# A change to a kernel

A Trainium2 kernel in raw Bass. Each change is traced through the code before it is run; then its result is given, and at the end why.

## The inputs

From the reference program:

~~~python
D_MODEL = 1024
BATCH = 1
SEQ = 128
DEPTH = 2
DEC_BATCH = 1
DEC_SEQ = 512
PAST_LEN = 256
GRID_W = 64
N_HEADS_A = 4
HEAD_DIM_A = 64
A_QK = N_HEADS_A * HEAD_DIM_A
A_V = N_HEADS_A * 2 * HEAD_DIM_A
D_INNER_B = D_MODEL // 2
HEAD_DIM_B = 64
N_HEADS_B = D_INNER_B // HEAD_DIM_B
N_GROUPS_B = 2
D_STATE = 128
D_CONV = 5
CONV_DIM_B = D_INNER_B + 2 * N_GROUPS_B * D_STATE
CHUNK = 128
W_IN0 = 4 * A_QK + A_V + D_INNER_B + CONV_DIM_B + 2 * N_HEADS_B
POOL_WINDOWS = (2, 4, 8, 16)
N_POOL_GROUPS = 4
POOL_GROUP_DIM = D_MODEL // N_POOL_GROUPS
D_FF = 4 * D_MODEL
N_MOD = 6
ROPE_BASE = 10000.0
LN_EPS = 1e-5
ALPHA = (2 * DEPTH) ** 0.25
BETA = (8 * DEPTH) ** -0.25
kernel_name = "diffattn_ssd_pool_prefix_dit_step"
~~~

The reference program's inputs, by name, type and shape:

~~~text
x_prompt: float32 [1, 128, 1024]
x_sample: float32 [1, 512, 1024]
cache_k_l0: float32 [1, 256, 2, 4, 64]
cache_v_l0: float32 [1, 256, 4, 128]
state_ssm_l0: float32 [1, 2, 8, 64, 128]
c: float32 [1, 1024]
c_ctx: float32 [1024]
w_mod_l0: float32 [1024, 6144]
b_mod_l0: float32 [6144]
w_in_l0: float32 [1024, 3088]
conv_w_l0: float32 [5, 1024]
conv_b_l0: float32 [1024]
a_log_l0: float32 [2, 8]
dt_bias_l0: float32 [2, 8]
d_skip_l0: float32 [8]
ssm_norm_w_l0: float32 [512]
lam_q1_l0: float32 [64]
lam_k1_l0: float32 [64]
lam_q2_l0: float32 [64]
lam_k2_l0: float32 [64]
subln_w_l0: float32 [128]
w_out_l0: float32 [1024, 1024]
ln1_g_l0: float32 [1024]
ln1_b_l0: float32 [1024]
w_up_l0: float32 [1024, 4096]
w_down_l0: float32 [4096, 1024]
ln2_g_l0: float32 [1024]
ln2_b_l0: float32 [1024]
w_mod_l1: float32 [1024, 6144]
b_mod_l1: float32 [6144]
w_in_l1: float32 [1024, 1024]
pool_w_l1: float32 [4, 256, 256]
pool_scale_l1: float32 [1024]
w_out_l1: float32 [1024, 1024]
ln1_g_l1: float32 [1024]
ln1_b_l1: float32 [1024]
w_up_l1: float32 [1024, 4096]
w_down_l1: float32 [4096, 1024]
ln2_g_l1: float32 [1024]
ln2_b_l1: float32 [1024]
~~~

## The kernel

This version passes the check below. Parts that the changes do not touch are left out, as marked.

~~~python
import math
from contextlib import ExitStack
import numpy as np
import concourse.bass as bass
from concourse import mybir
F32 = mybir.dt.float32
F32R = mybir.dt.float32r
ALU = mybir.AluOpType
ACT = mybir.ActivationFunctionType
AX = mybir.AxisListType
P = 128
D = 1024
KT = D // P
# ... lines 14 to 18 left out
BW = 256
BLK = KT * BW
# ... lines 21 to 42 left out
def shape_tables():
# ... lines 44 to 60 left out
    for g, w in enumerate(POOL_W):
        for pos, _, n in SEG:
            tt = np.arange(n)
            lo, hi = np.clip(tt - w // 2, 0, n), np.clip(tt + w - w // 2, 0, n)
            icnt[g, pos:pos + n] = np.float32(w) / (hi - lo).astype(np.float32)
    return (np.ascontiguousarray(head), np.ascontiguousarray(ssd),
            np.ascontiguousarray(rope.astype(np.float32)), icnt)
def weight_stream():
    s = []
    for q in range(4):
        s += [("mod", 0, q), ("mod", 0, 4 + q)]
        if q < 2:
            s += [("in", 0, C_XBC + BW * q)]
    s += [("in", 0, C_XBC + BW * j) for j in (2, 3)]
    s += [("in", 0, c) for c in (C_V, C_V + BW, 0, BW, 2 * BW)]
    mods = [(0, b) for b in list(range(8, 12)) + list(range(12, 20))]
    mods += [(1, b) for b in list(range(0, 8)) + list(range(12, 20))] + [(0, b) for b in range(20, 24)]
    for c, n in ((3 * BW, 2), (C_Z, 3), (C_Z + BW, 2)):
# ... lines 79 to 81 left out
    for layer in range(2):
        if layer == 1:
            s += [("mod", 1, 8), ("in", 1, 0), ("mod", 1, 9)] + [("in", 1, BW * j) for j in range(1, 4)] + [("pool", 1, 0)]
# ... lines 85 to 95 left out
def build(nc, A, O):
    S = weight_stream()
    NS = len(S)
# ... lines 99 to 109 left out
    w_k = [k for k in range(NS) if S[k][0] != "mod"]
    W_OUT = [w_ord[next(k for k in range(NS) if S[k][:2] == ("out", l))] for l in range(2)]
# ... lines 112 to 116 left out
    with ctx:
# ... lines 118 to 151 left out
        modrow = at("modrow", 203.6875, [P, 3, BW])
# ... lines 153 to 237 left out
        ps = ctx.enter_context(nc.psum_tensor("ps", [P, 8 * 512], F32))
        def bank(b, lo=0, hi=512):
            return ps[:, b * 512 + lo:b * 512 + hi]
# ... lines 241 to 244 left out
        mod_main, mod_row, mod_tr, mod_out = sem("mod_main"), sem("mod_row"), sem("mod_tr"), sem("mod_out")
# ... lines 246 to 287 left out
        acc_ok = sem("acc_ok")
# ... lines 289 to 297 left out
        u_mm, u_ev, pl_f, pl_hi, pl_lo, px_mm, px_f, px_hi, px_lo = (sem(n) for n in
            ("u_mm", "u_ev", "pl_f", "pl_hi", "pl_lo", "px_mm", "px_f", "px_hi", "px_lo"))
# ... lines 300 to 302 left out
        (x_prompt, x_sample, cache_k, cache_v, state_ssm, c_in, c_ctx) = (
            A[n] for n in ("x_prompt", "x_sample", "cache_k_l0", "cache_v_l0", "state_ssm_l0", "c", "c_ctx"))
        y_prompt, y_sample, new_k, new_v, new_ssm = O
        LAST = [(0, 0), (0, 1), (1, 0), (1, 1), (0, 2), (1, 2), (0, 3), (0, 4), (1, 3), (1, 4)]
        OUT_BANK = [4, 5, 6, 7, 3]
        TURN = (((0, 1), (2, 4), (0, 1), (5, 6), (7, 4)), ((0, 1), (2, 3), (0, 1), (4, 5), (6, 7)))
        TURN_AT = ((1, 2), (1, 2), (1, 2))
        LAST_BANK = [6, 4, 7, 5, 6, 7, 4, 5, 6, 7]
        LAST_FREE = [67, 69, 68, 70, 71, 73, 72, 74, 75, 76]
        FIRST = [(n, hf) for hf in range(2) for n in range(4)]
        def mlp_steps(eng):
            seq = [("up", 0), ("up", 1)]
            for c in range(NCHUNK - 1):
                seq += [("up", 2 * c + 2), ("up", 2 * c + 3), ("down", 2 * c), ("down", 2 * c + 1)]
            seq += [("down", 2 * NCHUNK - 2), ("down", 2 * NCHUNK - 1)]
            for kind, n in seq[2:PRE]:
                yield kind, n, None
            with eng.Fori(0, 2) as i:
                for kind, n in seq[PRE:PRE + BODY]:
                    yield kind, n, i
            for kind, n in seq[PRE + 2 * BODY:-2]:
                yield kind, n, None
        SITES = 32
        M_TAIL = 8 + SITES
# ... lines 327 to 333 stand in the diff
                return ATT_SLOT[k]
            if k in OUT_SLOT:
                return OUT_SLOT[k]
            return k % RING0 if k < FIRST_K else k % 2
        def raw_block(k):
            if k >= FIRST_K and raw_slot(k) == 2:
                return raw_pool[:] if k in OUT_SLOT else raw_att[:]
            if k in ATT_SLOT and raw_slot(k) > 2:
                return raw_split[raw_slot(k) - 3][:]
            if k in OUT_SLOT and raw_slot(k) > 2:
                return raw_gate[raw_slot(k) - 3][:]
            return raw[:, raw_slot(k), :] if raw_slot(k) < 2 else raw_more[:, raw_slot(k) - 2, :]
        def raw_before(k):
            same = [j for j in range(k) if raw_slot(j) == raw_slot(k)]
            return same[-1] if same else -1
        def raw_ready(eng, k, i=None):
            v_ = 16 * sum(raw_slot(j) == raw_slot(k) for j in range(k + 1))
            eng.wait_ge(raw_ld[raw_slot(k)], v_ if i is None else i * 64 + v_)
        def lin(v_, per, i):
            return v_ if i is None else i * per + v_
        K_UP = [next(k for k in range(NS) if S[k][:2] == ("up", l)) for l in range(2)]
        def read_by_pe(w):
            kind, layer, i = S[w_k[w]]
            if kind == "in":
# ... lines 358 to 360 left out
            if kind == "out":
                return out_mm, OUTS * layer + (5, 10, 10 + LAST.index((0, 4)) + 1, 20)[w - W_OUT[layer]], 0
# ... lines 363 to 366 left out
            if i >= 14:
                return dn_mm, DOWNS * layer + 70 + LAST.index((i - 14, 4)) + 1, 0
            return dn_mm, DOWNS * layer + 5 * i + 5, 20
        PRE, BODY = 10, 8
        NPROD, NCOMB = 7, 7
        SU, NS_UP, CONV_UP = 4, 12, 8
        OUTS, UPS, DOWNS = 4 * NT, CONV_UP + NS_UP * NPROD, 16 * NT
        PAR = [w % 2 for w in W_UP]
        PIECES = ((0,), (1, 2), (3,), (4,), (5,), (6,))
        def strassen(w):
            kind, _, n = S[w_k[w]]
            return kind == "up" and n >= SU
        def ring(w):
            kind, layer, _ = S[w_k[w]]
# ... lines 381 to 383 left out
            if w in W_OUT:
# ... lines 385 to 389 left out
        for w in range(nw):
            FREE.append([])
            for g, its in enumerate(ring(w)):
                need = {}
                for pos in its:
# ... lines 395 to 397 left out
                    if strassen(pw):
                        _, layer, n = S[w_k[pw]]
# ... lines 400 to 410 left out
        def at_ring(buf, its, cols=None):
            lo = its[0] % 4 * 512
            return buf[:, its[0] // 4, lo:lo + 512 * len(its)]
        def piece(w, g):
            k = w_k[w]
            r = raw_block(k)
            if not strassen(w):
                n = BLK // len(ring(w))
                return r[:, g * n:(g + 1) * n]
            r = r.rearrange("p (k n) -> p k n", n=BW)
            if g in (1, 4):
                return sb[:, 0:2, :] if g == 1 else sb[:, 2, :]
            return (r[:, 0:4, 0:P], None, r[:, 0:4, P:BW], r[:, 4:8, 0:P], None, r[:, 4:8, P:BW])[g]
        def ring_piece(buf, w, g):
            ap = at_ring(buf, ring(w)[g])
            if strassen(w) and g != 4:
                return ap.rearrange("p (k n) -> p k n", n=512 if g == 1 else P)
            return ap
        def sums_of(layer, u):
            return 4 * (NS_UP * layer + u - SU)
        SKIP = 17
        M_MIX = 8
        GATE_SUM, GATE_TURN = (9, 14, 16, 18), (10, 15, 17, 19)
        AFTER_SUM, AFTER_TURN = M_MIX + 10 + 12, M_MIX + 10 + 14
        ROWS_OF_GATE = (M_MIX + 4, M_TAIL, M_TAIL + 4, M_TAIL + 8)
        ROWS_OF_VECS = M_TAIL - 4
        def rows_stored(eng, m):
            for n in range(3):
# ... lines 439 to 446 stand in the diff
            if j % 3 == 2:
                return A["gate_parts"][GATES.index((layer, j)), :, :, cols]
            return A["vec_parts"][VECS.index((layer, j // 3 * 3)), :, j % 3, :, cols]
        block = ctx.enter_context(nc.Block())
        @block.sync
        def _(sp):
            def load(k, i=None):
                if k == THIRD_K:
                    sp.wait_ge(ib_mm, 8 * NT)
                if k == POOL_K + 1:
# ... lines 457 to 463 stand in the diff
                    sp.wait_ge(mod_main, m_ord[j] + 1)
                elif j >= 0:
                    sp.wait_ge(lo_done, lin(OPS[w_ord[j] + 1], PER, i))
                kind, layer, n = S[k]
                if kind == "up":
                    c0 = n * BW if i is None else bass.ds(i * (4 * BW) + n * BW, BW)
                    src = A[f"w_up_l{layer}"][:, slice(c0, c0 + BW) if i is None else c0]
                elif kind == "down":
                    r0 = (n // 2) * CHUNK
                    rows = slice(r0, r0 + CHUNK) if i is None else bass.ds(i * (2 * CHUNK) + r0, CHUNK)
                    src = A[f"w_down_l{layer}"][rows, (n % 2) * 512:(n % 2) * 512 + 512]
                elif kind == "out":
                    src = A[f"w_out_l{layer}"][(n % 2) * 512:(n % 2) * 512 + 512, (n // 2) * 512:(n // 2) * 512 + 512]
                elif kind == "pool":
                    src = A["pool_w_l1"].rearrange("g k n -> (g k) n")
                elif kind == "mod":
                    src = A[f"w_mod_l{layer}"][:, n * BW:(n + 1) * BW]
                else:
                    src = A[f"w_{kind}_l{layer}"][:, n:n + BW]
                src = src.rearrange("(k p) n -> p k n", p=P)
                sp.dma_start(raw_block(k).rearrange("p (k n) -> p k n", n=src.shape[2]), src) \
                    .then_inc(raw_ld[raw_slot(k)], 16)
            sp.dma_start(head[:], A["t_head"]).then_inc(ld_head, 16)
            sp.dma_start(vec_rows[0:8, 0, :], A["c"].rearrange("a (k p) -> (a k) p", p=P)).then_inc(ld_vec, 16)
# ... lines 488 to 514 left out
        def _(pool):
# ... lines 516 to 529 left out
            pool.wait_ge(mod_main, M_MIX)
# ... lines 531 to 643 left out
            pool.wait_ge(mod_main, M_TAIL + 2)
# ... lines 645 to 660 left out
        def _(pe):
# ... lines 662 to 670 left out
            def half_still(out, w_of, a_of, hf, nk):
                for k in range(nk):
                    for still, part in ((0, 0), (0, 1), (1, 0)):
                        mm = pe.matmul(out, w_of(still, k), a_of(part, k, hf),
                                       start=(k == 0 and part == 0 and still == 0),
                                       stop=(k == nk - 1 and still == 1))
                return mm
            def tokens_still(out, a_of, w_of, nk, first=True, last=True):
                for k in range(nk):
                    for still, part in ((0, 0), (0, 1), (1, 0)):
                        mm = pe.matmul(out, a_of(still, k), w_of(part, k),
                                       start=(first and k == 0 and part == 0 and still == 0),
                                       stop=(last and k == nk - 1 and still == 1))
                return mm
            def w_cols(w, row, lo, n):
                return lambda part, k: WP[part][:, w % 2, k * row + lo:k * row + lo + n]
            def h_cols(buf, k0=0):
                return lambda part, k, hf: buf[part][:, k0 + k, hf * HALF:(hf + 1) * HALF]
            def h_tile(buf, t, k0=0):
                return lambda part, k: buf[part][:, k0 + k, t * P:(t + 1) * P]
            def mod_product(m):
                raw_ready(pe, mod_k[m])
                if m < M_MIX:
                    lo = 6 * 512
# ... lines 695 to 701 stand in the diff
                    if m == AFTER_TURN:
                        pe.wait_ge(gate_cp, 1)
                for k in range(KT):
                    g = k % 4
                    mm = pe.matmul(ps[32 * g:32 * g + 32, lo:lo + BW], cpad[:, k, :],
                                   raw_block(mod_k[m])[:, k * BW:(k + 1) * BW], start=(k < 4), stop=(k >= 4))
                mm.then_inc(mod_main, 1)
            def mod_turn(m):
                pe.wait_ge(mod_row, m + 1)
                if m >= 1:
                    pe.wait_ge(mod_out, m)
                for n in range(2):
                    mm = pe.transpose(bank(7, n * P, (n + 1) * P), modrow[:, m % 3, n * P:(n + 1) * P], ident)
                mm.then_inc(mod_tr, 1)
            def gate_sum(n, slot, b, lo):
                pe.wait_ge(gate_rows_ld, 16 * (n + 1))
                pe.matmul(bank(b, lo, lo + 16), sum_rows[slot][0:64], sum16[0:64], start=True, stop=True).then_inc(mod_tr, 1)
            def gate_turn(n, b, lo):
                pe.wait_ge(mod_out, M_MIX + n + 1)
                pe.transpose(ps[0:16, b * 512 + lo:b * 512 + lo + P], gateT[:], ident).then_inc(mod_tr, 1)
            pe.wait_ge(ld_head, 16)
            pe.wait_ge(ld_vec, 16 * 7)
            pe.transpose(bank(6, 0, 72), vec_rows[0:72, 0, :], ident[0:72, 0:72])
            pe.transpose(bank(6, 128, 224), vec_rows[0:96, 2, :], ident[0:96, 0:96]).then_inc(vec_tr, 1)
# ... lines 726 to 736 left out
            def conv_in(f, ks):
# ... lines 738 to 740 left out
                return weights_still((bank(b, 0, HALF), bank(b + 1, 0, HALF)), w_cols(f // 2, BW, (f % 2) * P, P),
                                     h_cols(HP), KT, ks)
            mod_product(0)
            mod_product(1)
            mod_turn(0)
            mod_turn(1)
            mod_product(2)
            mod_product(3)
# ... lines 749 to 752 left out
            mod_product(4)
            conv_in(0, (2, 3))
            mod_product(5)
# ... lines 756 to 758 left out
            mod_product(6)
            conv_in(2, (0, 1, 2, 3))
            mod_product(7)
# ... lines 762 to 771 left out
            pe.wait_ge(mod_row, M_MIX)
            pe.wait_ge(mod_out, M_MIX)
# ... lines 774 to 786 left out
            def project_in(g):
# ... lines 788 to 796 left out
                tokens_still(bank(4 + g % 2, 0, BW), h_tile(HP, t), w_cols(4 + ib, BW, 0, BW), KT).then_inc(ib_mm, 1)
# ... lines 798 to 816 left out
            def chunk_sums():
                pe.wait_ge(dt_ok, 1)
                pe.wait_ge(mask_ok, 1)
                pe.wait_ge(mod_out, M_MIX)
# ... lines 821 to 836 left out
            todo = [M_MIX]
            def site_product():
                if todo[0] < M_MIX + SITES:
                    mod_product(todo[0])
# ... lines 841 to 1025 left out
                    if a < NA + 2:
                        turn_y(2 * (a - NA) + 1)
            def turn(i, t):
                pe.wait_ge(ln_n, NT * i + t + 1)
                if t in (2, 4):
                    pe.wait_ge(ln_ma, NT * i + t // 2)
                if t == 1 and i != 1:
                    pe.wait_ge(gate_cp, i + 2)
                if t == 0 and i == 2:
                    pe.wait_ge(gate_cp, 3)
                if t == 3 and i == 1:
                    pe.wait_ge(mod_row, M_TAIL + 2)
                for f in range(KT):
                    mm = pe.transpose(bank(TURN[i % 2][t][f // 4], (f % 4) * P, (f % 4 + 1) * P), x[:, t, f * P:(f + 1) * P],
                                      ident)
                mm.then_inc(ln_tr, 1)
            def project_out(layer):
                half = (4, 0) if layer == 0 else (0, 4)
                if layer == 0:
                    turn_o(0)
                    turn_o(1)
                if layer == 0:
                    pe.wait_ge(mod_row, M_TAIL)
                    pe.wait_ge(gate_cp, 1)
                for j in range(2):
# ... lines 1051 to 1058 stand in the diff
                                pe.wait_ge(pt_ev, NA)
                                pe.wait_ge(my_lo, 5)
                                pe.wait_ge(o_ev, NT)
                        if layer == 0 and j == 1:
                            pe.wait_ge(mix_lo, t + 1)
                        if layer == 1 and (j, t) == (0, 2):
                            pe.wait_ge(mod_row, 48)
                        tokens_still(bank(OUT_BANK[t]), h_tile(HP, t, half[j]), w_cols(w, 512, 0, 512), 4, j == 0, j == 1) \
                            .then_inc(out_mm, 1)
# ... lines 1068 to 1073 stand in the diff
                if layer == 0:
                    pe.wait_ge(vec_rows_ld, 16 * 3)
                    for n in range(3):
                        pe.matmul(bank(2, 32 * n, 32 * n + 32), sum_rows[n][:], sum32, start=True, stop=True) \
                            .then_inc(mod_tr, 1)
                gate_sum(2 * layer + 1, (3, 1)[layer], 2, 96)
                for n, (j, t) in enumerate(LAST):
                    if n == 2:
                        gate_turn(2 * layer + 1, 2, 128)
                    w = W_OUT[layer] + 2 + j
                    if t == 0:
                        pe.wait_ge(lo_done, OPS[w + 1])
                    if j == 0:
                        pe.wait_ge(out_ev, 2 * NT * layer + t + 1)
                    tokens_still(bank(OUT_BANK[t]), h_tile(HP, t, half[j]), w_cols(w, 512, 0, 512), 4, j == 0, j == 1) \
                        .then_inc(out_mm, 1)
                    last_turns(2 * layer, n)
            def last_turns(i, n):
                if n == LAST.index((1, 2)):
                    turn(i, 0)
                if n == LAST.index((0, 3)):
                    turn(i, 1)
                if n == LAST.index((0, 4)):
                    turn(i, 2)
            def last_down(layer):
                for n, (j, t) in enumerate(LAST):
                    d = 14 + j
                    w = w_ord[S.index(("down", layer, d))]
                    if t == 0:
                        pe.wait_ge(lo_done, OPS[w + 1])
                    if n == 0:
                        pe.wait_ge(sq_lo, 4 * NCHUNK * layer + 4 * NCHUNK)
                    pe.wait_ge(acc_ok, DOWNS * layer + LAST_FREE[n])
                    tokens_still(bank(LAST_BANK[n]), h_tile(UP_, t, 4), w_cols(w, 512, 0, 512), 4).then_inc(dn_mm, 1)
# ... lines 1108 to 1115 stand in the diff
                    if f % 2 == 0:
                        pe.wait_ge(lo_done, OPS[w + f // 2 + 1])
                    if n == 0:
                        pe.wait_ge(ln_lo, NT * i + 3)
                    if n == 4:
                        pe.wait_ge(ln_lo, NT * i + 5)
                    half_still(bank(4 * hf + f, 0, HALF), w_cols(w + f // 2, BW, (f % 2) * P, P), h_cols(HP), hf, KT) \
                        .then_inc(half1 if hf else half0, 1)
                    if n == TURN_AT[i][0]:
                        turn(i, 3)
                    if n == TURN_AT[i][1]:
                        turn(i, 4)
            def product(b, w, item, moving):
                pos = (item + 4 * (S[w_k[w]][1] and PAR[1] or PAR[0])) % 8
                for k in range(4):
                    for still, part in ((0, 0), (0, 1), (1, 0)):
                        lo = pos % 4 * 512 + k * P
                        mm = pe.matmul(bank(b, 0, HALF), WP[still][:, pos // 4, lo:lo + P], moving(part, k),
                                       start=(k == 0 and still == 0 and part == 0), stop=(k == 3 and still == 1))
                return mm
            def h_part(k0, hf):
                return lambda part, k: HP[part][:, k0 + k, hf * HALF:(hf + 1) * HALF]
            def t_part(k0, hf, low):
                return lambda part, k: low[:, k, :] if part else thi[:, k0 + k, hf * HALF:(hf + 1) * HALF]
# ... lines 1140 to 1142 left out
            def up(layer, u, i=None):
                w = w_ord[S.index(("up", layer, u))]
                if u < SU:
                    pe.wait_ge(lo_done, OPS[w + 1])
                    for m in range(2):
# ... lines 1148 to 1150 left out
                        weights_still((bank(b, 0, HALF), bank(b + 1, 0, HALF)), w_cols(w, BW, m * P, P),
# ... lines 1152 to 1168 left out
            def down(layer, d, i=None):
# ... lines 1170 to 1173 left out
                for t in range(NT):
                    g = 5 * d + t
                    if g >= 4:
                        pe.wait_ge(acc_ok, DOWNS * layer + lin(g - 3, 20, i))
                    tokens_still(bank(4 + g % 4), h_tile(UP_, t, 4 * (c % 2)), w_cols(w, 512, 0, 512), 4) \
                        .then_inc(dn_mm, 1)
            def mlp(layer):
                first_units(2 * layer, W_UP[layer], half_mm, up_mm)
                for kind, n, i in mlp_steps(pe):
                    (up if kind == "up" else down)(layer, n, i)
                last_down(layer)
            project_out(0)
            mlp(0)
            first_units(1, W_IN1, half_mm, u_mm)
            for jb in range(2, 4):
                w = W_IN1 + jb
                pe.wait_ge(lo_done, OPS[w + 1])
                for m in range(2):
                    f = 2 * jb + m
                    pe.wait_ge(u_ev, 1 if f == 4 else f - 1)
                    b = 2 * (f % 2)
                    weights_still((bank(b, 0, HALF), bank(b + 1, 0, HALF)), w_cols(w, BW, m * P, P), h_cols(HP), KT) \
                        .then_inc(u_mm, 1)
            w = W_IN1 + 4
            pe.wait_ge(lo_done, OPS[w + 1])
            for f in range(KT):
# ... lines 1200 to 1215 stand in the diff
        def _(act):
            def split_hi(w, i=None, ops=None):
                _, layer, u = S[w_k[w]]
                raw_ready(act, w_k[w], i)
                for g in ops or range(len(ring(w))):
                    for s_, val, per in FREE[w][g]:
                        act.wait_ge(s_, lin(val, per, i))
                    if strassen(w) and g in (1, 2, 4):
# ... lines 1224 to 1231 stand in the diff
                    act.wait_ge(mod_tr, m - 2)
                act.activation(modrow[:, m % 3, :], ps[:, lo:lo + BW], ACT.Copy).then_inc(mod_row, 1)
            def store_rows(m):
                act.wait_ge(mod_row, m + 1)
                for c in range(2):
                    act.dma_start(stored_at(m)[:, c], modrow[c:128:32, m % 3, :]).then_inc(row_st[m % 3], 16)
            def copy_gate(n, b, lo):
                act.wait_ge(mod_tr, GATE_TURN[n])
                if n >= 1:
                    act.wait_ge(gate_out, 16 * n)
                act.activation(gate_row[0:16], ps[0:16, b * 512 + lo:b * 512 + lo + P], ACT.Copy).then_inc(gate_cp, 1)
            def store_gate(n):
                act.wait_ge(gate_cp, n + 1)
                act.dma_start(A["gate_sums"][n], gate_row[0:16]).then_inc(gate_out, 16)
            def six(b, cols):
                return ps[:, b * 512:b * 512 + cols]
            for t in range(NT):
                src = x_sample[0, t * P:(t + 1) * P, :] if t < LAT else x_prompt[0]
                act.dma_start(x[:, t, :], src).then_inc(x_ld[t], 16)
            for n, name in enumerate(("ln1_g_l0", "ln1_b_l0", "ln2_g_l0", "ln2_b_l0", "ln1_g_l1", "ln1_b_l1")):
                act.dma_start(vec_rows[8 * n:8 * n + 8, 1, :], A[name].rearrange("(k p) -> k p", p=P)).then_inc(ld_ln, 16)
            act.wait_ge(vec_cp, 1)
            act.activation(thc[:, 0, :], vecT[:, 0:16], ACT.Tanh, scale=0.5).then_inc(small_act, 1)
            act.wait_ge(lam_s, 2)
            act.activation(lexp, lsum, ACT.Exp).then_inc(small_act, 1)
# ... lines 1257 to 1260 left out
            for q in range(4):
                mod_rows(2 * q)
                mod_rows(2 * q + 1)
# ... lines 1264 to 1266 left out
                if q < 2:
                    split_hi(q)
# ... lines 1269 to 1278 left out
            for jb in range(4):
                for m in range(2):
# ... lines 1281 to 1290 left out
                    if m == 1 and jb < 3:
                        split_hi(jb + 2)
                    if f >= 1:
                        conv_tanh(f - 1)
            def evac_v(g):
                ib, t = g // NT, g % NT
                act.wait_ge(ib_mm, g + 1)
                act.activation(v[:, 2 + t, ib * BW:(ib + 1) * BW], bank(4 + g % 2, 0, BW), ACT.Copy).then_inc(v_ev, 1)
# ... lines 1299 to 1319 left out
            todo = [M_MIX, M_MIX]
            def site_rows():
                if todo[0] < M_MIX + SITES:
                    mod_rows(todo[0])
                    todo[0] += 1
            def site_store():
                if todo[1] < todo[0]:
                    store_rows(todo[1])
                    todo[1] += 1
            def tanh_z(g):
# ... lines 1330 to 1332 left out
                act.activation(zth[:, g % 2, :], bank(4 + g % 2, 0, BW), ACT.Tanh, scale=0.5).then_inc(ib_z, 1)
# ... lines 1334 to 1336 left out
            for g in range(2 * NT):
                if g % NT == 0:
                    split_hi(5 + g // NT)
# ... lines 1340 to 1355 left out
            for g in range(2 * NT, 4 * NT):
                if g % NT == 0:
                    split_hi(5 + g // NT)
# ... lines 1359 to 1367 left out
            for j in range(2 * NT):
# ... lines 1369 to 1374 left out
                if j in (2, 8):
                    split_hi(9 + j // 8)
# ... lines 1377 to 1381 left out
            for j in range(2 * NT + 1, 4 * NT):
# ... lines 1383 to 1388 left out
                if j == 13:
                    split_hi(11)
# ... lines 1391 to 1433 left out
            for a in range(NA + 5):
# ... lines 1435 to 1449 left out
                if SKIP - 4 <= a < SKIP:
                    split_hi(W_OUT[0], None, (a - SKIP + 4,))
# ... lines 1452 to 1470 left out
            def affine(i, t):
                if i == 2 and t == 0:
                    act.wait_ge(lo_done, OPS[W_OUT[1] + 4])
# ... lines 1474 to 1483 left out
            def last_norms(i, w):
# ... lines 1485 to 1489 left out
                split_hi(w)
                affine(i, 2)
                split_hi(w + 1)
                if i == 1:
                    mod_rows(M_TAIL)
                    mod_rows(M_TAIL + 1)
# ... lines 1496 to 1526 left out
            def high_u(layer, u, m, i=None):
                n, c = 2 * u + m, u // 2
                act.wait_ge(sq_f[layer], lin(32 * layer + n + 1, 8, i))
                if c >= 2:
                    act.wait_ge(dn_mm, DOWNS * layer + lin(10 * (c - 1), 20, i))
                act.activation(uhi[:, 4 * (c % 2) + n % 4, :], quad[u % 2][m], ACT.Copy).then_inc(sq_hi, 1)
            def mlp(layer):
                for n, (f, hf) in enumerate(FIRST):
                    first_relu(layer, f, hf)
                    if n == 5:
                        split_hi(W_UP[layer] + 2)
                late = False
                for kind, n, i in mlp_steps(act):
                    w = w_ord[S.index((kind, layer, n))]
                    if kind == "down":
                        split_hi(w + 1, i, (0, 1, 2) if strassen(w + 1) else None)
                        late = True
                        continue
                    if n < SU:
                        split_hi(w + 1)
# ... lines 1547 to 1552 left out
                    if late:
                        split_hi(w, i, (3, 4, 5))
                        late = False
                    first_quad(layer, n, i)
                    if strassen(w + 1):
                        split_hi(w + 1, i, (0, 1, 2, 3, 4))
                        high_u(layer, n, 0, i)
                        split_hi(w + 1, i, (5,))
                    else:
                        split_hi(w + 1, i)
                        high_u(layer, n, 0, i)
                    high_u(layer, n, 1, i)
                split_hi(w_ord[S.index(("down", layer, 15))])
            def pool_high(f):
                act.wait_ge(pl_f, f + 1)
                w2 = POOL_W[f // 2] // 2
                pos, t0, cnt = SEG[0]
                act.activation(uhi[:, f, t0:t0 + cnt], pb[:, f % 3, pos - w2:pos - w2 + cnt], ACT.Copy)
                pos, t0, cnt = SEG[1]
                act.activation(uhi[:, f, t0:t0 + cnt], pb[:, f % 3, pos - w2:pos - w2 + cnt], ACT.Copy).then_inc(pl_hi, 1)
            act.wait_ge(mod_main, M_TAIL)
            for j in range(1, 4):
                split_hi(W_OUT[0] + j)
# ... lines 1576 to 1580 left out
            store_rows(M_TAIL)
            store_rows(M_TAIL + 1)
            def evac_u(f, hf):
                if hf == 0:
                    if f < 4:
                        act.wait_ge(half_mm, 4 + f + 1)
                    else:
                        act.wait_ge(u_mm, f + 1)
                    if f == 0:
                        act.wait_ge(zeros, 4)
                    if f >= 2:
                        act.wait_ge(pl_f, f - 1)
                    act.activation(ub[:, f % 2, 8:8 + HALF], bank(f if f < 4 else 2 * (f % 2), 0, HALF), ACT.Copy)
                    return
                b = 4 + f if f < 4 else 2 * (f % 2) + 1
                act.wait_ge(u_mm, f + 1)
                act.activation(ub[:, f % 2, 8 + HALF:520], bank(b, 0, 512 - HALF), ACT.Copy)
                act.activation(ub[:, f % 2, 536:664], bank(b, 512 - HALF, HALF), ACT.Copy).then_inc(u_ev, 1)
            for f, hf in ((0, 0), (1, 0), (0, 1), (1, 1)):
                evac_u(f, hf)
            split_hi(W_IN1 + 2)
            pool_high(0)
            for f in range(2, KT):
                evac_u(f, 0)
                evac_u(f, 1)
# ... lines 1606 to 1612 stand in the diff
                    act.wait_ge(px_lo, f - 1)
                r = tmp[:, f % 2, 0:TOK]
                act.activation(r.rearrange("p (b n) -> p b n", b=2), two(2 * (f % 2)), ACT.Copy,
# ... lines 1616 to 1631 stand in the diff
            split_hi(W_OUT[1] + 2)
            split_hi(W_OUT[1] + 3)
            copy_gate(3, 2, 128)
            store_gate(3)
            last_norms(2, W_UP[1])
            mlp(1)
            def moments(t):
                act.wait_ge(x_sum, t + 1)
                act.activation(tmp[:, 0, :], x[:, t, :], ACT.Copy, accum_out=lnmv[:, t, 0:1]).then_inc(x_mean, 1)
                act.wait_ge(x_mean, 3 * t + 1)
                act.activation(lnve[:, t, 0:1], lnmv[:, t, 0:1], ACT.Copy, scale=-1.0 / D).then_inc(x_mean, 1)
                act.wait_ge(x_mean, 3 * t + 2)
                act.activation(tmp[:, 1, :], x[:, t, :], ACT.Square, bias=lnve[:, t, 0:1],
                               accum_out=lnve[:, t, 1:2]).then_inc(x_mean, 1)
            for t in range(LAT):
                moments(t)
        @block.vector
        def _(dve):
            vn = [0]
            def mark(ins):
                ins.then_inc(vs, 1)
                vn[0] += 1
            def settle():
                dve.wait_ge(vs, vn[0])
            def split_lo(w, i=None, ops=None):
                for g in ops or range(len(ring(w))):
                    dve.wait_ge(hi_done, lin(OPS[w] + g + 1, PER, i))
                    dve.tensor_tensor(ring_piece(wlo, w, g), piece(w, g), ring_piece(whi, w, g).bitcast(F32),
                                      ALU.subtract).then_inc(lo_done, 1)
# ... lines 1661 to 1679 left out
            def gate_bias(n, b, lo):
                layer, j = GATES[n]
                dve.wait_ge(mod_tr, GATE_SUM[n])
                dve.tensor_tensor(gateT[:].rearrange("p (c f) -> p c f", c=2),
                                  bank(b, lo, lo + 16).rearrange("p (c f) -> p c f", c=2),
# ... lines 1685 to 1716 left out
            for q in range(4):
# ... lines 1718 to 1720 left out
                for f in (2 * q, 2 * q + 1):
                    for c, (lo, hi) in enumerate(((0, 512), (512, TOK))):
                        ins = dve.tensor_scalar(xT[:, f, lo:hi], xT[:, f, lo:hi], modT[:, 0, 1, f, c:c + 1],
# ... lines 1724 to 1727 left out
                if q < 2:
                    split_lo(q)
# ... lines 1730 to 1751 left out
            for jb in range(4):
                for m in range(2):
                    f = 2 * jb + m
                    if m == 1 and jb < 3:
                        split_lo(jb + 2)
# ... lines 1757 to 1759 left out
            split_lo(5)
# ... lines 1761 to 1777 left out
            split_lo(6)
# ... lines 1779 to 1813 left out
            def evac_in(g):
                n, blk, t = g - 2 * NT, g // NT - 2, g % NT
                src = bank(4 + g % 2, 0, BW)
# ... lines 1817 to 1852 left out
            def evac_z(g):
                t, half = g % NT, g // NT - 6
                dve.wait_ge(ib_z, g - 6 * NT + 1)
                dve.scalar_tensor_tensor(zs[:, t, half * BW:(half + 1) * BW], zth[:, g % 2, :], 1.0,
                                         bank(4 + g % 2, 0, BW), ALU.add, ALU.mult).then_inc(ib_ev, 1)
# ... lines 1858 to 1898 left out
            for g in range(2 * NT, 4 * NT):
                evac_in(g)
                if g in (2 * NT + 2, 3 * NT + 2):
                    split_lo(5 + g // NT)
# ... lines 1903 to 1914 left out
            for j in range(2 * NT):
# ... lines 1916 to 1918 left out
                if j in (3, 9):
                    split_lo(9 + j // 8)
# ... lines 1921 to 1931 left out
            for s in range(8):
# ... lines 1933 to 1935 left out
                if j == 14:
                    split_lo(11)
# ... lines 1938 to 1991 left out
            for a in range(NA + 7):
# ... lines 1993 to 2013 left out
                if SKIP - 4 <= a < SKIP:
                    split_lo(W_OUT[0], None, (a - SKIP + 4,))
# ... lines 2016 to 2036 left out
            def down_group(layer, d, t, i=None):
                g = 5 * d + t
                dst = acc[:, t, (d % 2) * 512:(d % 2) * 512 + 512]
                dve.wait_ge(dn_mm, DOWNS * layer + lin(g + 1, 20, i))
                if g < 10:
                    dve.tensor_copy(dst, bank(4 + g % 4)).then_inc(acc_ok, 1)
                    return
                dve.wait_ge(acc_ok, DOWNS * layer + lin(g - 9, 20, i))
                dve.tensor_tensor(dst, dst, bank(4 + g % 4), ALU.add).then_inc(acc_ok, 1)
            def gated_sum(layer, t):
# ... lines 2047 to 2049 left out
                dve.wait_ge(acc_ok, DOWNS * layer + 65 + t + 1)
# ... lines 2051 to 2054 left out
            def last_group(layer, n):
                j, t = LAST[n]
                cols = slice(j * 512, (j + 1) * 512)
                dve.wait_ge(dn_mm, DOWNS * layer + 70 + n + 1)
                dve.wait_ge(acc_pre[layer], NT * layer + t + 1)
                dve.tensor_tensor(pg[:, n % 2, :], bank(LAST_BANK[n]), gate[:, 0, int(t == LAT), cols],
                                  ALU.mult).then_inc(acc_ok, 1)
                dve.wait_ge(acc_ok, DOWNS * layer + 70 + n + 1)
# ... lines 2063 to 2116 left out
            def weight_sums(w, i=None):
                _, layer, u = S[w_k[w]]
                c = sums_of(layer, u)
                r = raw_block(w_k[w]).rearrange("p (k n) -> p k n", n=BW)
                a11, a12, a21, a22 = r[:, 0:4, 0:P], r[:, 4:8, 0:P], r[:, 0:4, P:BW], r[:, 4:8, P:BW]
                s2, s1, s4 = (sb[:, n, :].rearrange("p (k n) -> p k n", n=P) for n in range(3))
                raw_ready(dve, w_k[w], i)
# ... lines 2124 to 2168 left out
            def up_step(layer, u, i, late):
# ... lines 2170 to 2175 left out
                if late:
                    split_lo(w, i, (3, 4, 5))
                if two_ups:
                    weight_sums(w + 1, i)
                    split_lo(w + 1, i, (0,))
# ... lines 2181 to 2184 left out
                split_lo(w + 1, i, (1,) if two_ups else (0,))
                combine(q22, q12, 3, layer, pr + 4, c + 2, i)
                combine(q21, q21, 3, layer, pr + 4, c + 2, i)
                split_lo(w + 1, i, (2,) if two_ups else (1,))
                combine(q11, q11, 0, layer, pr + 5, c + 1, i)
                if two_ups:
                    split_lo(w + 1, i, (3,))
# ... lines 2192 to 2194 left out
                if two_ups:
                    split_lo(w + 1, i, (4,))
# ... lines 2197 to 2200 left out
                if two_ups:
                    split_lo(w + 1, i, (5,))
# ... lines 2203 to 2224 left out
            def mlp(layer):
                for n, (f, hf) in enumerate(FIRST):
                    first_low(layer, f, hf)
                    if n == 5:
                        split_lo(W_UP[layer] + 2)
# ... lines 2230 to 2232 left out
                for kind, n, i in mlp_steps(dve):
# ... lines 2234 to 2238 left out
                    if kind == "up":
                        split_lo(w + 1)
# ... lines 2241 to 2257 left out
                    split_lo(w + 1, i, (0, 1, 2) if strassen(w + 1) else None)
                    for t in range(NT):
                        down_group(layer, n, t, i)
                        if n == 13:
                            if t == LAT:
                                split_lo(w_ord[S.index(("down", layer, 15))])
# ... lines 2264 to 2276 left out
                for n in range(8):
# ... lines 2278 to 2282 left out
                    if n == 6:
                        split_lo(W_IN1)
# ... lines 2285 to 2288 left out
                split_lo(W_IN1 + 1)
# ... lines 2290 to 2293 left out
            def project_out(layer):
                split_lo(W_OUT[layer] + 1)
# ... lines 2296 to 2300 left out
                split_lo(W_OUT[layer] + 2)
# ... lines 2302 to 2309 left out
                split_lo(W_OUT[layer] + 3)
# ... lines 2311 to 2316 left out
                split_lo(W_UP[layer])
# ... lines 2318 to 2321 left out
                split_lo(W_UP[layer] + 1)
# ... lines 2323 to 2328 left out
            def pooled(f):
                g = f // 2
                dve.wait_ge(u_ev, f + 1)
# ... lines 2332 to 2348 left out
                                           ic[:, g % 2, pos:pos + cnt], ALU.mult))
                settle()
                pos, cnt = SEG[0][0], SEG[1][0] + P - SEG[0][0]
                dve.scalar_tensor_tensor(res[:, pos - w2:pos - w2 + cnt], res[:, pos - w2:pos - w2 + cnt],
                                         1.0 / POOL_W[g], ub[:, f % 2, pos:pos + cnt], ALU.mult, ALU.subtract) \
                    .then_inc(pl_f, 1)
            def pooled_low(f):
                dve.wait_ge(pl_hi, f + 1)
                w2 = POOL_W[f // 2] // 2
                for n, (pos, t0, cnt) in enumerate(SEG):
                    ins = dve.tensor_tensor(ulo[:, f, t0:t0 + cnt], pb[:, f % 3, pos - w2:pos - w2 + cnt],
                                            uhi[:, f, t0:t0 + cnt].bitcast(F32), ALU.subtract)
                    if n == 0:
                        mark(ins)
                ins.then_inc(pl_lo, 1)
            split_lo(W_IN1 + 2)
            for f in range(KT):
                pooled(f)
                if f in (3, 5):
                    split_lo(W_IN1 + (f + 3) // 2)
                if f >= 1:
                    pooled_low(f - 1)
            pooled_low(KT - 1)
            for f in range(KT):
# ... lines 2373 to 2380 stand in the diff
          "w_mod_l0", "b_mod_l0", "w_in_l0", "conv_w_l0", "conv_b_l0", "a_log_l0", "dt_bias_l0", "d_skip_l0",
          "ssm_norm_w_l0", "lam_q1_l0", "lam_k1_l0", "lam_q2_l0", "lam_k2_l0", "subln_w_l0", "w_out_l0",
          "ln1_g_l0", "ln1_b_l0", "w_up_l0", "w_down_l0", "ln2_g_l0", "ln2_b_l0",
          "w_mod_l1", "b_mod_l1", "w_in_l1", "pool_w_l1", "pool_scale_l1", "w_out_l1",
          "ln1_g_l1", "ln1_b_l1", "w_up_l1", "w_down_l1", "ln2_g_l1", "ln2_b_l1"]
OUTPUTS = [(1, P, D), (1, LAT * P, D), (1, P, 2, NH_A, DH), (1, P, NH_A, 2 * DH), (1, 2, NH_B, 64, P)]
def kernel(**inputs):
    import concourse.bacc as bacc
    from concourse.bass_utils import run_bass_kernel_spmd
    nc = bacc.Bacc("TRN2", target_bir_lowering=False, num_devices=1)
    arrays, aps = {}, {}
    tables = dict(zip(("t_head", "t_ssd", "t_rope", "t_icnt"), shape_tables()))
    for name in INPUTS + list(tables):
        a = np.ascontiguousarray(tables[name] if name in tables else inputs[name])
        arrays[f"in_{name}"] = a
        aps[name] = nc.dram_tensor(f"in_{name}", a.shape, mybir.dt.from_np(a.dtype), kind="ExternalInput").ap()
    outs = [nc.dram_tensor(f"out_{i}", s, F32, kind="ExternalOutput").ap() for i, s in enumerate(OUTPUTS)]
    for name, shape in (("x_spill", (NT * P, D)), ("gate_parts", (4, 4, 2, D)), ("vec_parts", (3, 4, 2, 2, D)),
                        ("gate_sums", (4, 16, P))):
        aps[name] = nc.dram_tensor(name, shape, F32, kind="Internal").ap()
    build(nc, aps, outs)
    r = run_bass_kernel_spmd(nc, [arrays], core_ids=[0])
    return tuple(r.results[0][f"out_{i}"] for i in range(len(OUTPUTS)))
~~~

## The check

Each version is built for the chip and then run in the instruction-level simulator with its race detector on. The run must end, and the outputs must be finite and agree with the reference within bounds. A version can fail by a data race, a semaphore race, a deadlock, NaN or inf, wrong values, a read of memory that it has not written, or a refusal by the build. The simulator fills memory that was never written with NaN and refuses most reads of bytes that still belong to an earlier tile. The race detector takes semaphore waits and drains, with what follows from them, as order. Queue order serves between TensorE's matmuls and transposes, except in the row-tile case below; on another engine it does not order a compute instruction's write after an earlier compute instruction's read, whatever the distance. It also counts as data races, when nothing orders them, two engines on one PSUM bank and 32-partition quadrant, reads included; two matmuls from different row tiles of one tiling mode into one bank and quadrant; and two Pool instructions in which different Q7 cores both read or both write the same 16 partitions, the cores being counted from each operand's start partition. A wait on an engine's compute instruction covers its earlier compute instructions. Most reads of SBUF or PSUM bytes last written under another tensor's name are refused, padding included.

## Change 1, to the kernel above

~~~diff
--- before.py
+++ after.py
@@ -327,7 +327,7 @@
         THIRD_K = mod_k[22]
         POOL_K = w_k[W_IN1 + 4]
         MIX_K = mod_k[M_TAIL]
-        OUT_SLOT = dict(zip(range(MIX_K, MIX_K + 17), (4, 0, 2, 1, 0, 1, 0, 3, 4, 1, 2, 0, 3, 4, 1, 0, 2)))
+        OUT_SLOT = dict(zip(range(MIX_K, MIX_K + 17), (4, 0, 2, 1, 0, 1, 0, 3, 4, 1, 0, 3, 4, 1, 2, 0, 3)))
         ATT_SLOT = dict(zip(range(THIRD_K, THIRD_K + 22), (2, 0, 1, 3, 4, 2, 0, 1, 3, 4, 2, 0, 1, 3, 4, 2, 0, 3, 4, 1, 0, 1)))
         def raw_slot(k):
             if k in ATT_SLOT:
@@ -439,8 +439,10 @@
                 eng.wait_ge(row_st[n], 32 * sum(j % 3 == n for j in range(M_MIX, m)))
         def tail_bank(m):
             if m in (M_TAIL, M_TAIL + 1):
-                return 4 + m - M_TAIL
+                return 4
             return 6 if m > M_TAIL and m % 2 else 7
+        def tail_lo(m):
+            return tail_bank(m) * 512 + BW * (m == M_TAIL + 1)
         def stored_at(m):
             _, layer, b = S[mod_k[m]]
             j, cols = b // 4, slice(b % 4 * BW, (b % 4 + 1) * BW)
@@ -457,7 +459,7 @@
                     sp.wait_ge(acc_ok, DOWNS)
                 if k == MIX_K + 2:
                     sp.wait_ge(acc_pre[0], 2)
-                if k == w_k[W_OUT[1]]:
+                if k == w_k[W_OUT[1] + 1]:
                     sp.wait_ge(pl_lo, KT)
                 j = raw_before(k)
                 if j >= 0 and S[j][0] == "mod":
@@ -695,7 +697,7 @@
                     if m >= 1:
                         pe.wait_ge(mod_row, m)
                 else:
-                    lo = tail_bank(m) * 512
+                    lo = tail_lo(m)
                     pe.wait_ge(mod_row, m if m <= M_TAIL else m - 1)
                     if m == AFTER_SUM:
                         pe.wait_ge(mod_out, M_MIX + 1)
@@ -1051,8 +1053,10 @@
                     w = W_OUT[layer] + j
                     pe.wait_ge(lo_done, OPS[w + 1])
                     for t in range(NT):
-                        if layer == 1 and j == 0:
-                            pe.wait_ge(px_lo, KT)
+                        if layer == 1 and t == 0:
+                            pe.wait_ge(px_lo, 4 if j == 0 else KT)
+                        if layer == 1 and (j, t) == (0, 4):
+                            pe.wait_ge(px_f, KT)
                         if layer == 0 and j == 0:
                             pe.wait_ge(my_lo, 4 if t == LAT else t + 1)
                             if t == 0:
@@ -1068,6 +1072,7 @@
                         if layer == 0 and j == 0 and t < 3:
                             turn_o(2 + t)
                         if layer == 1 and (j, t) == (0, 3):
+                            pe.wait_ge(px_f, KT)
                             gate_sum(2, 0, 1, 0)
                         if layer == 1 and (j, t) == (1, 0):
                             gate_turn(2, 1, 128)
@@ -1108,8 +1113,8 @@
                     if layer == 0:
                         last_turns(1, n)
                 if layer == 0:
+                    pe.wait_ge(acc_ok, DOWNS * layer + 77)
                     for n in range(2):
-                        pe.wait_ge(acc_ok, DOWNS * layer + 77 + n)
                         mod_product(M_TAIL + n)
             def first_units(i, w, half0, half1):
                 for n, (f, hf) in enumerate(FIRST):
@@ -1200,16 +1205,14 @@
                 g, m = f // 2, f % 2
                 pe.wait_ge(pl_lo, 2 * g + 2)
                 if f < 2:
-                    pe.wait_ge(u_ev, KT)
+                    pe.wait_ge(u_ev, KT - 1 + f)
                 else:
                     pe.wait_ge(px_f, f - 1)
                 b = 2 * (f % 2)
                 weights_still((bank(b, 0, HALF), bank(b + 1, 0, HALF)), w_cols(w, BW, 2 * g * BW + m * P, P),
                               h_cols(UP_, 2 * g), 2).then_inc(px_mm, 1)
-                if f < 4:
+                if f < 6:
                     mod_product(M_TAIL + 2 + f)
-            mod_product(46)
-            mod_product(47)
             project_out(1)
             mlp(1)
         @block.scalar
@@ -1224,8 +1227,8 @@
                         act.wait_ge(sums, lin(sums_of(layer, u) + {1: 2, 2: 3, 4: 4}[g], 16, i))
                     act.activation(ring_piece(whi, w, g), piece(w, g), ACT.Copy).then_inc(hi_done, 1)
             def mod_rows(m):
-                lo = (6 if m < M_MIX else tail_bank(m)) * 512
-                act.wait_ge(mod_main, m + 1)
+                lo = 6 * 512 if m < M_MIX else tail_lo(m)
+                act.wait_ge(mod_main, m + (2 if m == M_TAIL else 1))
                 if m >= M_MIX + 3:
                     act.wait_ge(row_st[m % 3], 32 * ((m - M_MIX) // 3))
                 elif m >= 3:
@@ -1606,7 +1609,6 @@
                 pool_high(f - 1)
                 if f in (3, 5):
                     split_hi(W_IN1 + (f + 3) // 2)
-            pool_high(KT - 1)
             for f in range(KT):
                 act.wait_ge(px_mm, f + 1)
                 if f >= 2:
@@ -1616,16 +1618,14 @@
                                scale=vecT[:, 64 + f:65 + f]).then_inc(px_f, 1)
                 act.wait_ge(px_f, f + 1)
                 act.activation(hhi[:, f, :], r, ACT.Copy).then_inc(px_hi, 1)
-                if 1 <= f < 5:
+                if f == 0:
+                    pool_high(KT - 1)
+                if 1 <= f < 7:
                     store_rows(M_TAIL + 1 + f)
-                if 3 <= f < 7:
-                    split_hi(W_OUT[1], None, (f - 3,))
                 if f < 4:
+                    split_hi(W_OUT[1], None, (f,))
+                if f < 6:
                     mod_rows(M_TAIL + 2 + f)
-            mod_rows(46)
-            mod_rows(47)
-            store_rows(46)
-            store_rows(47)
             split_hi(W_OUT[1] + 1)
             copy_gate(2, 1, 128)
             store_gate(2)
@@ -2373,8 +2373,8 @@
                 dve.wait_ge(px_hi, f + 1)
                 dve.tensor_tensor(hlo[:, f, :], tmp[:, f % 2, 0:TOK], hhi[:, f, :].bitcast(F32), ALU.subtract) \
                     .then_inc(px_lo, 1)
-                if 3 <= f < 7:
-                    split_lo(W_OUT[1], None, (f - 3,))
+                if f < 4:
+                    split_lo(W_OUT[1], None, (f,))
             project_out(1)
             mlp(1)
 INPUTS = ["x_prompt", "x_sample", "cache_k_l0", "cache_v_l0", "state_ssm_l0", "c", "c_ctx",
~~~

### Trace

1. The hunks, in order.
 - OUT_SLOT: the last seven of 17 raw slots go from (0,3,4,1,0,2), preceded by 2, to 0,3,4,1,2,0,3.
 - tail_bank/tail_lo: modulation products 40 and 41 share bank 4, columns 0-255 and 256-511.
 - SP: the `pl_lo` wait moves from W_OUT[1] to W_OUT[1]+1.
 - mod_product and mod_rows take tail_lo; the row copy of 40 waits for `mod_main` 42.
 - project_out(1): `px_lo` becomes 4 or KT, and two `px_f` waits appear.
 - last_down: one `acc_ok` wait, 77.
 - PE pool loop: `u_ev` is KT-1+f, and products 42-47 all sit inside the loop.
 - ACT: pool_high(7), the row copies and stores, and the W_OUT[1] splits move.
 - DVE: split_lo of W_OUT[1] moves to f = 0..3.

2. Bank 4 for products 40 and 41. Does the second product disturb the first? Each quadrant has two matmuls, start at k<4 and then an add. Product 40 is finished in issue order before 41 starts. By the Trainium skill's PSUM page, a start clears bits over bank and quadrant but leaves data, so columns 0-255 keep their sums. ACT reads 40 only at `mod_main` 42, so it never meets PE in that bank. Product 41 waits `mod_row` m-1 = 40, so there is no circular wait with the copy of 40.

3. Is bank 4 free at that point? LAST_BANK holds 4 at n=1 and n=6. The release of n=6 is 70+6+1 = 77, exactly the hoisted wait. Bank 5 is no longer written by these products. `turn(1,3)`, into banks 4 and 5, waits `mod_row` 42, which covers both copies.

4. Raw slots. MIX_K is product 40, followed by in 0, product 41, in 1-3 and pool at indices 1 to 6. The rest of the stream is left out, but six products and four outs make the remaining ten. Old slot 2 with the `pl_lo` wait on W_OUT[1] fits the order 42, 43, 44, out0, 45, 46, 47, out1, out2, out3. New slots are then 3,4,1 / 0 / 3,4,1 / 2,0,3. Out1 takes slot 2, the pool buffer, and the moved wait sits on it. Slot totals over the 17 entries: slot 0 has five, slot 1 has four, before and after, so the later loop counts of slots 0 and 1 are unchanged.

5. Reuse and load order on SP. Out0 in slot 0 waits pool's lo_done. Product 45 waits 42's `mod_main`, 46 waits 43, 47 waits 44. Pool's split happens at f=5 of the u loop, before the px loop. None of these needs a later load, so SP advances.

6. Out3 in slot 3 is raw_gate[0]. The wait at POOL_K+1 for `acc_ok` DOWNS, on the first slot-3 load, suggests that it overlays the gate that last_group reads. Could the gate 3 reload overwrite it? ACT runs `split_hi(W_OUT[1] + 3)` before copy_gate(3) and store_gate(3), so its read is earlier. The DVE read in `split_lo(W_OUT[layer] + 3)` is not ordered by those lines alone; the gate reload and the place of gate_bias(3) are left out. Open, with no printed conflict.

7. The px loop on PE. Banks for f=0 are 0 and 1, last used by u at f=6, freed by `u_ev` 7. For f=1 they are 2 and 3, freed at 8. KT-1+f gives 7 and 8. ACT's overwrite of hhi waits `px_mm` 1, which comes after all u matmuls on PE, and matmuls complete in order.

8. pool_high(7) now follows px f=0 on ACT. Deadlock? px_mm 1 needs `pl_lo` 2, `u_ev` 7 and the pool weights, none of them from pool_high(7). DVE's pooled_low(7) needs `pl_hi` 8, ACT needs `pl_f` 8 from pooled(7), which needs `u_ev` 8, all issued earlier. PE f=6 needs `pl_lo` 8, delivered after that; ACT at f=2 needs `px_lo` 1, which DVE gives after pooled_low(7). The chain ends.

9. The same move lets the tmp[:,0] write of f=0 overlap pooled(7) on DVE. Does pooled use tmp as scratch? Lines 2332 to 2348 are left out. The printed end uses pb, ub and ic only, and pool_high reads pb. No conflict is printed.

10. Row buffers. mod_rows(45) at f=3 waits row_st[0] for 32·12; residue-0 rows 9..42 are twelve, and store 42 is issued at f=1. mod_rows(46) at f=4 waits 32·12 on residue 1, rows 10..43, store 43 at f=2. mod_rows(47) at f=5 waits 32·13 on residue 2, rows 8..44, store 44 at f=3. Store 47 falls at f=6. PE's product 47 at f=5 waits `mod_row` 46, from the copy at f=3. These counts match.

11. Splits of W_OUT[1] at f=0..3 use `(f,)`, a non-empty tuple even at 0, and ACT and DVE issue in the same sequence. By w%2 the four pieces would replace those of W_IN1+3, which PE reads in the u products before px. The printed w_cols fits; the FREE body is partly left out.

12. project_out(1). half is (0,4): j=0 reads h tiles 0-3, written by `px_lo` 4; j=1 reads 4-7 and waits KT. Banks 4,5 are clear, 6 is preceded by `mod_row` 48, which also covers 7. Bank 3 at (0,4) would collide with px f=7's evacuation, and `px_f` KT stands in front. gate_sum into bank 1 also waits `px_f` KT, covering f=6.

13. Every changed count agrees with its producer. The riskiest new access is out3 in the gate overlay, with a second risk in tmp under pooled(7); ACT's split_hi before store_gate(3) orders half of the first. If either broke, it would be a data race. The forecast is a pass.

Verdict before the run: it passes the check (chance of passing: 62 in 100).

### Result

The version passed the check. It also gave the right result on a Trainium2 chip.

## Why change 1 passed

A near version failed with a data race:

~~~text
PsumBankConflict: PSUM bank conflict (core 0): Activation READ(ps) and the earlier PE WRITE(ps) both use PSUM bank 4, partitions 0-31, and nothing orders them: the earlier instruction is PE instruction #4978 and engine Activation is only synchronized with PE instructions through #4973.
Prior Instruction I-6023 :  PE Matmult out=[dt.float32@ps_set+2304:[[4096, 32], [1, 256]]] in=[dt.float32@raw_pool_54_set+1024:[[2048, 128], [1, 256]], dt.float32@cpad_69_set+128:[[256, 128], [1, 32]]] start_tensor_calc=False stop_tensor_calc=True tile_size=(128, 32) tile_position=(0, 0) 
[cut]
~~~

From that version to this one:

~~~diff
--- before.py
+++ after.py
@@ -1229,5 +1229,5 @@
             def mod_rows(m):
                 lo = 6 * 512 if m < M_MIX else tail_lo(m)
-                act.wait_ge(mod_main, m + 1)
+                act.wait_ge(mod_main, m + (2 if m == M_TAIL else 1))
                 if m >= M_MIX + 3:
                     act.wait_ge(row_st[m % 3], 32 * ((m - M_MIX) // 3))
~~~

The change puts products 40 and 41 in one PSUM bank: `tail_bank` now returns 4 for both, and `tail_lo` gives columns 0-255 and 256-511. The columns are disjoint, but the rule covers bank and 32-partition quadrant. The Trainium skill's PSUM page says two engines there collide even at disjoint columns, and the message enforces the same rule.

The line that keeps it right is `act.wait_ge(mod_main, m + (2 if m == M_TAIL else 1))`. ACT's copy of 40 waits for `mod_main` 42, so both products have finished. Of the row copies, product 41 waits only for `mod_row` 40, which the copies before row 40 supply, so there is no cycle.

The near version waited `m + 1`, which is 41 and leaves product 41 running. Its message names a PE write at `ps_set+2304`, that is 4*512 + 256, the first column of product 41, against an Activation read of `ps` in bank 4. PE instruction #4978 lay beyond #4973, the last one Activation was ordered with. The differing line is the whole repair.

Before the change the two products used banks 4 and 5, which made `m + 1` sufficient. The bank's earlier user is closed by `acc_ok` 77, the release of `LAST_BANK` entry n=6, and the later `turn(1, 3)` by `mod_row` 42.

The trace in hindsight. The forecast was right. Step 2 decided it: ACT reads row 40 only at `mod_main` 42, and of the row copies product 41 needs only `mod_row` 40. Step 3 closes the bank's users before and after.

Slot totals of five and four, the row-store counts of 12, 12 and 13, and the px bank releases 7 and 8 all recount.

Steps 6, 9 and 11 rested partly on left-out lines: the gate reload, `tmp` in `pooled`, and the FREE body. The simulator pass shows no reported race there. The chip run gave the right result but does not separately prove those orders. Step 13 ranked the gate overlay as riskiest; the near run shows the shared bank was the sharper risk.

To carry over. When two matmul outputs are packed into one PSUM bank and another engine copies them out, check that the first copy waits for the last matmul into that bank and quadrant, or that the first matmul of the second output waits for the copy, even if the columns are disjoint. Where the copy waits for the last matmul, check too that the last matmul does not wait for that copy.
